# A change to a kernel

A Trainium2 kernel in raw Bass for eight cores. Each change is traced through the code before it is run; then its result is given, and at the end why.

## The inputs

From the reference program:

~~~python
D_MODEL = 1024
BATCH = 4
SEQ = 8192
DEPTH = 1
N_META = 16
GLA_HEADS = 4
GLA_DK = D_MODEL // 2
GLA_DV = D_MODEL
GLA_DKH = GLA_DK // GLA_HEADS
GLA_DVH = GLA_DV // GLA_HEADS
GLA_RANK = 16
GATE_TAU = 16.0
CHUNK = 64
META_PAD = CHUNK - N_META
CONF_CH = D_MODEL
CONF_K = 31
D_FF = 2816
FFN_K = 3
IN_WIDTHS = (GLA_DK, GLA_DK, GLA_DV, GLA_DV, GLA_RANK, 2 * CONF_CH, D_MODEL, D_MODEL)
N_IN = sum(IN_WIDTHS)
RMS_EPS = 1e-6
LN_EPS = 1e-5
def setup_inputs(seed: int = 0) -> dict:
    key = jax.random.key(seed)
    ks = jax.random.split(key, 24)
    nrm = lambda k, shape, s: jax.random.normal(k, shape, jnp.float32) * s
    return {
        "x": nrm(ks[0], (BATCH, SEQ, D_MODEL), 1.0),
        "meta_tokens": nrm(ks[1], (N_META, D_MODEL), 1.0),
        "norm_mix_g": 1.0 + nrm(ks[2], (DEPTH, D_MODEL), 0.02),
        "w_in": nrm(ks[3], (DEPTH, D_MODEL, N_IN), D_MODEL ** -0.5),
        "w_alpha_up": nrm(ks[4], (DEPTH, GLA_RANK, GLA_DK), GLA_RANK ** -0.5),
        "b_alpha": nrm(ks[5], (DEPTH, GLA_DK), 0.1),
        "gla_norm_g": 1.0 + nrm(ks[6], (DEPTH, GLA_DV), 0.02),
        "w_gla_o": nrm(ks[7], (DEPTH, GLA_DV, D_MODEL), GLA_DV ** -0.5),
        "conf_dw_w": nrm(ks[8], (DEPTH, CONF_K, CONF_CH), CONF_K ** -0.5),
        "conf_dw_b": nrm(ks[9], (DEPTH, CONF_CH), 0.02),
        "conf_ln_g": 1.0 + nrm(ks[10], (DEPTH, CONF_CH), 0.02),
        "conf_ln_b": nrm(ks[11], (DEPTH, CONF_CH), 0.02),
        "w_conf_o": nrm(ks[12], (DEPTH, CONF_CH, D_MODEL), CONF_CH ** -0.5),
        "w_out": nrm(ks[13], (DEPTH, D_MODEL, D_MODEL), D_MODEL ** -0.5),
        "norm_ffn_g": 1.0 + nrm(ks[14], (DEPTH, D_MODEL), 0.02),
        "w_up": nrm(ks[15], (DEPTH, D_MODEL, 2 * D_FF), D_MODEL ** -0.5),
        "ffn_dw_w": nrm(ks[16], (DEPTH, FFN_K, D_FF), FFN_K ** -0.5),
        "ffn_dw_b": nrm(ks[17], (DEPTH, D_FF), 0.02),
        "w_down": nrm(ks[18], (DEPTH, D_FF, D_MODEL), D_FF ** -0.5),
        "final_norm_g": 1.0 + nrm(ks[19], (D_MODEL,), 0.02),
    }
~~~

## The kernel

This version passes the check below. Parts that the changes do not touch are left out, as marked.

~~~python
import numpy as np
from contextlib import ExitStack
import concourse.bass as bass
import concourse.mybir as mybir
from concourse.bass_utils import run_bass_kernel_spmd
F32 = mybir.dt.float32
BF16 = mybir.dt.bfloat16
AF = mybir.ActivationFunctionType
ALU = mybir.AluOpType
D = 1024
NB = 3
TTM = NB * 128
DFF = 2816
NFC = DFF // 128
CK = 31
HALO = CK - 1
N_IN = 7184
RMS_EPS = 1e-6
LN_EPS = 1e-5
NSLOT = 5
NPE_TAPS = 29
NPSUM = 8
R_FG, R_G1, R_GG, R_CB, R_LG, R_LB, R_G2, R_CW, R_BA, R_FF = 0, 1, 2, 3, 4, 5, 6, 7, 38, 39
NROW = 64
class Bank:
    def __init__(self, b, n):
        self.b = b
        self.n = n
class Banks:
    def __init__(self):
        self.nxt = 0
        self.held = set()
        self.count = [0] * NPSUM
        self.at = {}
    def take(self, *name, hold=False):
        while self.nxt in self.held:
            self.nxt = (self.nxt + 1) % NPSUM
        b = self.nxt
        self.nxt = (b + 1) % NPSUM
        if hold:
            self.held.add(b)
        u = Bank(b, self.count[b])
        self.count[b] += 1
        self.at[name] = u
        return u
    def free(self, u):
        self.held.discard(u.b)
def build_program(npre_blocks, nfull_blocks):
    nc = bass.Bass("TRN2", target_bir_lowering=False)
    dt = lambda name, shape, dtype, kind: nc.dram_tensor(name, shape, dtype, kind=kind).ap()
# ... lines 51 to 71 left out
    def ws_piece(W, c0, ncols=256):
        return (W[:, c0:c0 + ncols].rearrange("(k p) j -> p k j", p=128), 8, ncols)
    def as_piece(W, k0, nk, c0):
        return (W[k0 * 128:(k0 + nk) * 128, c0:c0 + 512].rearrange("(k p) j -> p k j", p=128), nk, 512)
    def add(name, spec):
        pid[name] = len(pieces)
        pieces.append(spec)
# ... lines 79 to 109 left out
    NP = len(pieces)
    wsc = nc.dram_tensor("wsc", [NP, 128, 2048], BF16, kind="Internal").ap()
# ... lines 112 to 117 left out
    NPRE = len(pre_nb)
    assert nfull_blocks % NB == 0
    NFULL = nfull_blocks // NB
    nbs = pre_nb + [NB] * NFULL
    blk0 = [sum(nbs[:g]) for g in range(len(nbs) + 1)]
    order = [pid[n] for _ in range(NPRE) for n in pre_names] + [pid[n] for _ in range(NFULL) for n in full_names]
    with ExitStack() as stack:
        sb = lambda name, shape, dtype: stack.enter_context(nc.sbuf_tensor(name, shape, dtype))
        sem = lambda name: stack.enter_context(nc.semaphore(name))
        hb = [sb(f"hb{i}", [128, NB, D], F32) for i in range(2)]
        xn = sb("xn", [128, NB, D], BF16)
        Fm = [sb(f"Fm{i}", [128, 8, TTM], BF16) for i in range(2)]
# ... lines 130 to 155 left out
        identb = sb("identb", [128, 128], BF16)
# ... lines 157 to 162 left out
        st_ss = sb("st_ss", [128, 16], F32)
# ... lines 164 to 166 left out
        psb = [stack.enter_context(nc.psum_tensor(f"ps{i}", [128, 512], F32)) for i in range(NPSUM)]
        filled = [sem(f"filled{i}") for i in range(NPSUM)]
        drained = [sem(f"drained{i}") for i in range(NPSUM)]
# ... lines 170 to 183 left out
        ss_done = sem("ss_done")
        ln_done = sem("ln_done")
        rstd_done = sem("rstd_done")
        xn_pre = sem("xn_pre")
        xn_done = sem("xn_done")
# ... lines 189 to 213 left out
        P = Banks()
        U = P.at
        piece_free = []
        def actT(m):
            if m < 8:
                return sg1[:, m, :]
            if m < 16:
                return sg2[:, m - 8, :]
            if m < 20:
                return qt[:, m - 16, :]
            return kt[:, m - 20, :]
        def y32(c):
            return ebt[:, c, :] if c < 4 else enbt[:, c - 4, :]
        def cv(c, r_):
            return colv[:, c, r_:r_ + 1]
        def ffv(m, v_):
            s_, c = divmod(m, 8)
            return cv(c, R_FF + v_ * 3 + s_)
# ... lines 232 to 237 left out
        for v_ in range(4):
# ... lines 239 to 242 left out
        CST = 16 * (3 + len(vrows))
        def full(*name):
            u = U[name]
            return filled[u.b], u.n + 1
        def empty(*name):
            u = U[name]
            return drained[u.b], u.n + 1
        def S_new(blk, h):
            return (S_done, 2 * blk + h // 2 + 1) if h % 2 == 0 else empty('dS', blk, h // 2)
        def tensor_program(pe):
            seq = {'i': 0}
            def piece(name):
                i = seq['i']
                assert order[i] == pid[name], (name, i)
                seq['i'] = i + 1
                _, k, j = pieces[pid[name]]
                pe.wait_ge(piece_in[i % NSLOT], 16 * (i // NSLOT + 1))
                return wsl[i % NSLOT][:, 0:k * j].rearrange("p (k j) -> p k j", k=k)
            def take(*name, hold=False):
                u = P.take(*name, hold=hold)
                if u.n:
                    pe.wait_ge(drained[u.b], u.n)
                return u
            def wait_drained(*name):
                u = U[name]
                pe.wait_ge(drained[u.b], u.n + 1)
            def ws_matmul(u, wp, jc, src, TT):
                for k in range(8):
                    ins = pe.matmul(psb[u.b][:, 0:TT], wp[:, k, jc * 128:(jc + 1) * 128], src[:, k, 0:TT],
                                    start=(k == 0), stop=(k == 7))
                ins.then_inc(filled[u.b], 1)
            def ws_piece_done(u):
                piece_free.append((filled[u.b], u.n + 1))
            halves = {'n': 0}
            def as_group(tag, g, names, srcf, nb, nks):
                us = [take(*tag, b, hold=True) for b in range(nb)]
                kbase = 0
                for pi, nm in enumerate(names):
                    wp = piece(nm)
                    nk = nks[pi]
                    last = pi == len(names) - 1
                    for b in range(nb):
                        for kk in range(nk):
                            kc = kbase + kk
                            src = srcf(kc, b)
                            ins = pe.matmul(psb[us[b].b][:, 0:512], src[:, b * 128:(b + 1) * 128], wp[:, kk, :],
                                            start=(kc == 0), stop=(last and kk == nk - 1))
                        if last:
                            ins.then_inc(filled[us[b].b], 1)
                    if last:
                        piece_free.append((filled[us[-1].b], us[-1].n + 1))
                    else:
                        ins.then_inc(half_read, 1)
                        halves['n'] += 1
                        piece_free.append((half_read, halves['n']))
                    kbase += nk
                for u in us:
                    P.free(u)
            def transposes(tag, g, nb, ready):
                for b in range(nb):
                    u = take(tag, g, b)
                    s_, v_ = ready(b)
                    pe.wait_ge(s_, v_)
                    pst = psb[u.b][:, :].bitcast(BF16)
                    for c in range(8):
                        ins = pe.transpose(pst[:, c * 128:(c + 1) * 128], xn[:, b, c * 128:(c + 1) * 128], identb[:, :])
                    ins.then_inc(filled[u.b], 1)
            def alpha_and_k(g, TT, nb):
                wp = piece('alr')
                u = take('alr', g)
                for b in range(nb):
                    wait_drained('tru', g, b)
                for k in range(8):
                    ins = pe.matmul(psb[u.b][0:16, 0:TT], wp[:, k, 0:16], Fm[0][:, k, 0:TT],
                                    start=(k == 0), stop=(k == 7))
                ins.then_inc(filled[u.b], 1)
                ws_piece_done(u)
                if g == 0:
                    pe.wait_ge(wau_in, 16)
                wait_drained('alr', g)
                for h in range(4):
                    u = take('z', g, h)
                    pe.matmul(psb[u.b][:, 0:TT], wau[:, h * 128:(h + 1) * 128], alr_sb[:, 0:TT],
                              start=True, stop=True).then_inc(filled[u.b], 1)
                for i in range(2):
                    wp = piece(('k', i))
                    for jc in range(2):
                        u = take('k', g, 2 * i + jc)
                        ws_matmul(u, wp, jc, Fm[0], TT)
                    ws_piece_done(u)
            def v_proj(g, nb):
                for gg in range(2):
                    as_group(('v', g, gg), gg, [('v', gg, 0), ('v', gg, 1)], lambda kc, b: Fm[0][:, kc, :], nb, [4, 4])
            def kT_block(g, b):
                blk = blk0[g] + b
                u = take('kT', blk)
                pst = psb[u.b][:, :].bitcast(BF16)
                if b == 0:
                    for h in range(4):
                        wait_drained('k', g, h)
                for h in range(4):
                    ins = pe.transpose(pst[:, h * 128:(h + 1) * 128], kt[:, h, b * 128:(b + 1) * 128], identb[:, :])
                ins.then_inc(filled[u.b], 1)
            def state_block(g, b):
                blk = blk0[g] + b
                for hp in range(2):
                    u = take('dS', blk, hp)
                    if hp == 0:
                        wait_drained('kT', blk)
                        wait_drained('v', g, 0, b)
                        wait_drained('v', g, 1, b)
                    for hh in range(2):
                        h = 2 * hp + hh
                        ins = pe.matmul(psb[u.b][:, hh * 256:(hh + 1) * 256], kTs[:, b % 2, h * 128:(h + 1) * 128],
                                        vt[:, b, h * 256:(h + 1) * 256], start=True, stop=True)
                    ins.then_inc(filled[u.b], 1)
            pe.wait_ge(cst_in, CST)
            for c in range(8):
                u = take('vec', c)
                pe.transpose(psb[u.b][:, 0:NROW], vecs[0:NROW, 0, c * 128:(c + 1) * 128],
                             identf[0:NROW, 0:NROW]).then_inc(filled[u.b], 1)
            pe.wait_ge(identb_done, 1)
            for g in range(NPRE):
                nb = nbs[g]
                transposes('tru', g, nb, lambda b: (xn_pre, blk0[g] + b + 1))
                alpha_and_k(g, nb * 128, nb)
                v_proj(g, nb)
                for b in range(nb):
                    kT_block(g, b)
                    state_block(g, b)
            def head_transposes(ti):
                transposes('tru', NPRE + ti, NB, lambda b: (xn_done, 2 * NB * ti + b + 1))
            for ti in range(NFULL):
                g = NPRE + ti
                TT = TTM
                if ti == 0:
                    head_transposes(0)
                alpha_and_k(g, TT, NB)
# ... lines 381 to 403 left out
                def gla_scores(b):
                    sl = slice(b * 128, (b + 1) * 128)
                    u = take('sc', g, b)
                    if b == 0:
                        for h in range(4):
                            wait_drained('k', g, h)
                            wait_drained('q', g, h)
                    for h in range(4):
                        ins = pe.matmul(psb[u.b][:, h * 128:(h + 1) * 128], kt[:, h, sl], qt[:, h, sl],
                                        start=True, stop=True)
                    ins.then_inc(filled[u.b], 1)
                def gla_out(b):
                    sl = slice(b * 128, (b + 1) * 128)
                    blk = blk0[g] + b
                    us = [take('o', blk, 0, hold=True), take('o', blk, 1, hold=True)]
                    if blk:
                        pe.wait_ge(Sbf_done, 4 * blk)
                    wait_drained('sc', g, b)
                    wait_drained('v', g, 0, b)
                    wait_drained('v', g, 1, b)
                    for h in range(4):
                        u = us[h // 2]
                        oc = slice((h % 2) * 256, (h % 2 + 1) * 256)
                        pe.matmul(psb[u.b][:, oc], qt[:, h, sl], Sbf[:, h, :], start=True, stop=False)
                        ins = pe.matmul(psb[u.b][:, oc], sTs[:, b % 2, h * 128:(h + 1) * 128],
                                        vt[:, b, h * 256:(h + 1) * 256], start=False, stop=True)
                        if h % 2 == 1:
                            ins.then_inc(filled[u.b], 1)
                    state_block(g, b)
                    P.free(us[0])
                    P.free(us[1])
                gla_scores(0)
                kT_block(g, 0)
                for b in range(NB):
                    if b + 1 < NB:
                        gla_scores(b + 1)
                        kT_block(g, b + 1)
                    gla_out(b)
                transposes('trog', g, NB, lambda b: (drained[U['o', blk0[g] + b, 1].b], U['o', blk0[g] + b, 1].n + 1))
                um = take('mean', g, hold=True)
                uq = take('msq', g, hold=True)
                def stats_mm(c):
                    wait_drained('cv', g, c)
                    ins = pe.matmul(psb[um.b][:, 0:TT], onesb[:, :], ybf[:, c % 2, 0:TT], start=(c == 0), stop=(c == 7))
                    if c == 7:
                        ins.then_inc(filled[um.b], 1)
                    ins = pe.matmul(psb[uq.b][:, 0:TT], onesb[:, :], ysq[:, c % 2, 0:TT], start=(c == 0), stop=(c == 7))
                    if c == 7:
                        ins.then_inc(filled[uq.b], 1)
                    else:
                        ins.then_inc(stats_read, 1)
                if ti == 0:
                    pe.wait_ge(diag_done, 8 * NPE_TAPS)
                else:
                    pe.wait_ge(halo_done, ti)
                for c in range(8):
                    u = take('cv', g, c)
# ... lines 461 to 469 left out
                P.free(uq)
                for i in range(4):
                    wp = piece(('go', i))
                    for jc in range(2):
                        u = take('go', g, 2 * i + jc)
                        if i == 0 and jc == 0:
                            for b in range(NB):
                                wait_drained('trog', g, b)
                        ws_matmul(u, wp, jc, Fm[1], TT)
                    ws_piece_done(u)
                for i in range(4):
                    wp = piece(('co', i))
                    for jc in range(2):
                        u = take('co', g, 2 * i + jc)
                        if i == 0 and jc == 0:
                            pe.wait_ge(sc_done, 8 * ti + 8)
                        ws_matmul(u, wp, jc, Fm[0], TT)
                    ws_piece_done(u)
                def mg_src(kc, b):
                    if b == 0:
                        pe.wait_ge(mg_done, 8 * ti + kc + 1)
                    return Fm[1][:, kc, :]
                for gg in range(2):
                    as_group(('wo', g, gg), gg, [('wo', gg, 0), ('wo', gg, 1)], mg_src, NB, [4, 4])
                transposes('tru2', g, NB, lambda b: (xn_done, 2 * NB * ti + NB + b + 1))
                for i in range(11):
                    wp = piece(('ua', i))
                    if i == 0:
                        for b in range(NB):
                            wait_drained('tru2', g, b)
                    uas = []
                    for jc in range(2):
                        u = take('ua', g, 2 * i + jc, hold=True)
                        uas.append(u)
                        ws_matmul(u, wp, jc, Fm[0], TT)
                    ws_piece_done(u)
# ... lines 506 to 513 left out
                def act_src(kc, b):
                    if b == 0:
                        wait_drained('ub', g, kc)
                    return actT(kc)
# ... lines 518 to 520 left out
        def scalar_program(act):
            n = {'ss': 0, 'ln': 0, 'rstd': 0}
            def rstd_chain(ncols, dim, eps):
                act.activation(out=st_l[:, 0:ncols], in_=st_ss[:, 0:ncols], func=AF.Ln, scale=1.0 / dim,
                               bias=eps)._wait_ge(ss_done, n['ss']).then_inc(ln_done, 1)
                n['ln'] += 1
                act.activation(out=st_r[:, 0:ncols], in_=st_l[:, 0:ncols], func=AF.Exp,
                               scale=-0.5)._wait_ge(ln_done, n['ln']).then_inc(rstd_done, 1)
                n['rstd'] += 1
            def squares(hbuf, junk_of, nb, ready):
                for b in range(nb):
                    act.activation(out=junk_of(b), in_=hbuf[:, b, :], func=AF.Square,
                                   accum_out=st_ss[:, b:b + 1])._wait_ge(*ready(b)).then_inc(ss_done, 1)
                    n['ss'] += 1
            def scale_rows(hbuf, nb):
                for b in range(nb):
                    act.activation(out=xn[:, b, :], in_=hbuf[:, b, :], func=AF.Copy, scale=st_r[:, b:b + 1])._wait_ge(
                        rstd_done, n['rstd']).then_inc(xn_done, 1)
            def evict_transposes(tag, g, nb, grow, dst):
                for b in range(nb):
                    u = U[tag, g, b]
                    pst = psb[u.b][:, :].bitcast(BF16)
                    for c in range(8):
                        ins = act.activation(out=dst[:, c, b * 128:(b + 1) * 128], in_=pst[:, c * 128:(c + 1) * 128],
                                             func=AF.Copy, scale=cv(c, grow))
                        if c == 0:
                            ins._wait_ge(*full(tag, g, b))
                    ins.then_inc(drained[u.b], 1)
            def alpha(g, TT, nb, every):
                u = U['alr', g]
                act.activation(out=alr_sb[:, 0:TT], in_=psb[u.b][0:16, 0:TT],
                               func=AF.Copy)._wait_ge(*full('alr', g)).then_inc(drained[u.b], 1)
                if g == 0:
                    act.wait_ge(negb_done, 1)
                for h in range(4):
                    u = U['z', g, h]
                    if 4 * g + h >= 3:
                        act.wait_ge(scan_done, 4 * g + h - 2)
                    act.activation(out=a_e[:, h % 3, 0:TT], in_=psb[u.b][:, 0:TT], func=AF.Exp, scale=-1.0,
                                   bias=negb[:, h:h + 1])._wait_ge(*full('z', g, h)).then_inc(drained[u.b], 1)
                    act.activation(out=a_e[:, h % 3, 0:TT], in_=a_e[:, h % 3, 0:TT], func=AF.Ln,
                                   bias=1.0)._wait_ge(*empty('z', g, h)).then_inc(sp_ln, 1)
                    if every:
                        act.activation(out=ebt[:, h, 0:TT], in_=a_B[:, h % 2, 0:TT], func=AF.Exp,
                                       scale=-1.0 / 16)._wait_ge(scan_done, 4 * g + h + 1).then_inc(eb_done, 1)
                    else:
                        for b in range(nb):
                            c_ = b * 128 + 127
                            ins = act.activation(out=ebt[:, h, c_:c_ + 1], in_=a_B[:, h % 2, c_:c_ + 1],
                                                 func=AF.Exp, scale=-1.0 / 16)
                            if b == 0:
                                ins._wait_ge(scan_done, 4 * g + h + 1)
                        ins.then_inc(eb_done, 1)
                    act.activation(out=enbt[:, h, 0:TT], in_=a_B[:, h % 2, 0:TT], func=AF.Exp,
                                   scale=1.0 / 16).then_inc(enb_done, 1)
            def kT_evict(g, b):
                blk = blk0[g] + b
                u = U['kT', blk]
                if blk >= 2:
                    act.wait_ge(*full('dS', blk - 2, 1))
                act.activation(out=kTs[:, b % 2, :], in_=psb[u.b][:, :].bitcast(BF16)[:, 0:512],
                               func=AF.Copy)._wait_ge(*full('kT', blk)).then_inc(drained[u.b], 1)
            act.wait_ge(cst_in, CST)
            act.activation(out=identb[:, :], in_=identf[:, :], func=AF.Copy).then_inc(identb_done, 1)
            act.wait_ge(negb_done, 1)
            for g in range(NPRE):
                nb = nbs[g]
                def ready(b):
                    if g:
                        act.wait_ge(*full('tru', g - 1, nbs[g - 1] - 1))
                    return x_in[g % 2], 16 * (g // 2 + 1)
                squares(hb[g % 2], lambda b: xn[:, b, :], nb, ready)
                if g:
                    act.wait_ge(xn_pre, blk0[g])
                rstd_chain(nb, D, RMS_EPS)
                evict_transposes('tru', g, nb, R_G1, Fm[0])
                alpha(g, nb * 128, nb, False)
                for b in range(nb):
                    kT_evict(g, b)
            def head_norm(ti):
                g = NPRE + ti
                H = hb[g % 2]
                def ready(b):
                    if b == 0 and ti == 0:
                        act.wait_ge(*full('tru', g - 1, nbs[g - 1] - 1))
                        act.wait_ge(xn_pre, blk0[NPRE])
                    elif b == 0:
                        act.wait_ge(*full('tru2', g - 1, NB - 1))
                    return x_in[g % 2], 16 * (g // 2 + 1)
                squares(H, lambda b: xn[:, b, :], NB, ready)
                rstd_chain(NB, D, RMS_EPS)
                scale_rows(H, NB)
            for ti in range(NFULL):
                g = NPRE + ti
                TT = TTM
                H = hb[g % 2]
# ... lines 617 to 620 left out
                for gg in range(2):
                    for b in range(NB):
                        u = U['v', g, gg, b]
                        act.activation(out=vt[:, b, gg * 512:(gg + 1) * 512], in_=psb[u.b][:, 0:512],
                                       func=AF.Copy)._wait_ge(*full('v', g, gg, b)).then_inc(drained[u.b], 1)
                for gg in range(2):
                    for b in range(NB):
                        u = U['r', g, gg, b]
                        act.activation(out=rs[:, b, gg * 512:(gg + 1) * 512], in_=psb[u.b][:, 0:512],
                                       func=AF.Silu)._wait_ge(*full('r', g, gg, b)).then_inc(drained[u.b], 1)
                for c in range(8):
                    u = U['c2', g, c]
                    if c >= 2:
                        act.wait_ge(*empty('c1', g, c - 2))
                    act.activation(out=a_B[:, c % 2, 0:TT], in_=psb[u.b][:, 0:TT],
                                   func=AF.Sigmoid)._wait_ge(*full('c2', g, c)).then_inc(drained[u.b], 1)
                for nm, sg in (('gg', sg1), ('gc', sg2)):
                    for c in range(8):
                        u = U[nm, g, c]
                        act.activation(out=sg[:, c, 0:TT], in_=psb[u.b][:, 0:TT],
                                       func=AF.Sigmoid)._wait_ge(*full(nm, g, c)).then_inc(drained[u.b], 1)
                kT_evict(g, 0)
                for b in range(NB):
# ... lines 644 to 646 left out
                    for h in range(4):
                        if h % 2 == 0:
                            act.wait_ge(*full('o', blk, h // 2))
                        act.activation(out=Sbf[:, h, :], in_=S32[:, h, :],
                                       func=AF.Copy)._wait_ge(*S_new(blk, h)).then_inc(Sbf_done, 1)
                    for h in range(4):
                        u = U['o', blk, h // 2]
                        ins = act.activation(out=junk[:, :], in_=psb[u.b][:, (h % 2) * 256:(h % 2 + 1) * 256],
                                             func=AF.Square, accum_out=st_ss[:, h:h + 1])
                        ins._wait_ge(ss_done, n['ss']).then_inc(ss_done, 1)
                        n['ss'] += 1
                    if b:
# ... lines 659 to 661 left out
                for c in range(8):
# ... lines 663 to 668 left out
                    act.activation(out=ysq[:, c % 2, 0:TT], in_=psb[u.b][:, 0:TT], func=AF.Square,
                                   bias=cv(c, R_CB)).then_inc(drained[u.b], 1)
                um = U['mean', g]
                act.activation(out=a_e[:, 0, 0:TT], in_=psb[um.b][:, 0:TT],
                               func=AF.Copy)._wait_ge(*full('mean', g)).then_inc(mu_done, 1)
                act.activation(out=a_e[:, 2, 0:TT], in_=a_e[:, 1, 0:TT], func=AF.Ln,
                               bias=LN_EPS)._wait_ge(var_done, ti + 1).then_inc(lnv_done, 1)
                act.activation(out=psb[um.b][:, 0:TT], in_=a_e[:, 2, 0:TT], func=AF.Exp,
                               scale=-0.5)._wait_ge(lnv_done, ti + 1).then_inc(lrstd_done, 1)
                for c in range(8):
                    z_ = (z_done, 7 * ti + c + 1) if c < 7 else empty('msq', g)
                    act.activation(out=Fm[0][:, c, 0:TT], in_=mtmp[:, c % 2, 0:TT], func=AF.Silu, scale=cv(c, R_LG),
                                   bias=cv(c, R_LB))._wait_ge(*z_).then_inc(sc_done, 1)
                def ready2(b):
                    return empty('wo', g, 1, b)
# ... lines 684 to 689 left out
                for m in range(NFC):
                    if m >= 2:
                        act.wait_ge(*empty('ub', g, m - 2))
                    act.activation(out=a_B[:, m % 2, 0:TT], in_=a_e[:, m % 3, 0:TT],
                                   func=AF.Silu)._wait_ge(ff_done, 5 * (NFC * ti + m + 1)).then_inc(silu_done, 1)
                if ti + 1 < NFULL:
                    evict_transposes('tru', g + 1, NB, R_G1, Fm[0])
                squares(H, lambda b: rs[:, b, :], NB, lambda b: empty('dn', g, 1, b))
                rstd_chain(NB, D, RMS_EPS)
        def vector_program(dve):
# ... lines 700 to 713 left out
            for c in range(8):
                u = U['vec', c]
                dve.tensor_copy(colv[:, c, :], psb[u.b][:, 0:NROW])._wait_ge(*full('vec', c)).then_inc(drained[u.b], 1)
                dve.wait_ge(drained[u.b], u.n + 1)
            dve.tensor_scalar(negb[:, :], colv[:, 0:4, R_BA], -1.0, None, ALU.mult).then_inc(negb_done, 1)
            dve.wait_ge(zeros_done, 1)
            def scans(g, TT):
                for h in range(4):
                    if 4 * g + h >= 2:
                        dve.wait_ge(enb_done, 4 * g + h - 1)
                    dve.tensor_tensor_scan(a_B[:, h % 2, 0:TT], rmask[:, 0:TT], a_e[:, h % 3, 0:TT], 0.0,
                                           ALU.mult, ALU.add)._wait_ge(sp_ln, 4 * g + h + 1).then_inc(scan_done, 1)
            def k_evict(g, TT):
                for h in range(4):
                    u = U['k', g, h]
                    dve.wait_ge(enb_done, 4 * g + h + 1)
                    dve.tensor_tensor(kt[:, h, 0:TT], psb[u.b][:, 0:TT], enbt[:, h, 0:TT],
                                      ALU.mult)._wait_ge(*full('k', g, h)).then_inc(drained[u.b], 1)
            def state_block(g, b, pre):
                blk = blk0[g] + b
                for hp in range(2):
                    u = U['dS', blk, hp]
                    dve.wait_ge(*full('dS', blk, hp))
                    for hh in range(2):
                        h = 2 * hp + hh
                        el = ebt[:, h, b * 128 + 127:b * 128 + 128]
                        ins = dve.scalar_tensor_tensor(S32[:, h, :], psb[u.b][:, hh * 256:(hh + 1) * 256], el,
                                                       Sdec[:, h % 2, :], ALU.mult, ALU.add)
                        ins._wait_ge(Sdec_done, 4 * blk + h + 1)
                        if hh == 0:
                            ins.then_inc(S_done, 1)
                        else:
                            ins.then_inc(drained[u.b], 1)
                        if pre:
                            dve.tensor_copy(Sbf[:, h, :], S32[:, h, :])._wait_ge(*S_new(blk, h)).then_inc(Sbf_done, 1)
            for g in range(NPRE):
                nb = nbs[g]
                TT = nb * 128
                dve.wait_ge(rstd_done, g + 1)
                for b in range(nb):
                    dve.tensor_scalar(xn[:, b, :], hb[g % 2][:, b, :], st_r[:, b:b + 1], None,
                                      ALU.mult).then_inc(xn_pre, 1)
                scans(g, TT)
                k_evict(g, TT)
                for gg in range(2):
                    for b in range(nb):
                        u = U['v', g, gg, b]
                        dve.tensor_copy(vt[:, b, gg * 512:(gg + 1) * 512],
                                        psb[u.b][:, 0:512])._wait_ge(*full('v', g, gg, b)).then_inc(drained[u.b], 1)
                for b in range(nb):
                    state_block(g, b, True)
            for ti in range(NFULL):
                g = NPRE + ti
                TT = TTM
                H = hb[g % 2]
                base = NPRE + 1 + ti * 6
                scans(g, TT)
                k_evict(g, TT)
                for h in range(4):
                    u = U['q', g, h]
                    dve.wait_ge(eb_done, 4 * g + h + 1)
                    dve.scalar_tensor_tensor(qt[:, h, 0:TT], psb[u.b][:, 0:TT], 128.0 ** -0.5, ebt[:, h, 0:TT],
                                             ALU.mult, ALU.mult)._wait_ge(*full('q', g, h)).then_inc(drained[u.b], 1)
                if ti:
                    dve.wait_ge(halo_done, ti)
                for c in range(8):
                    u = U['c1', g, c]
                    dve.wait_ge(*empty('c2', g, c))
                    dve.tensor_tensor(cbuf[:, c, HALO:HALO + TT], psb[u.b][:, 0:TT], a_B[:, c % 2, 0:TT],
                                      ALU.mult)._wait_ge(*full('c1', g, c)).then_inc(drained[u.b], 1)
                def masked(b):
                    u = U['sc', g, b]
                    if b >= 2:
                        dve.wait_ge(*full('o', blk0[g] + b - 2, 1))
                    dve.tensor_tensor(sTs[:, b % 2, :], psb[u.b][:, 0:512], mask4[:, :],
                                      ALU.mult)._wait_ge(*full('sc', g, b)).then_inc(drained[u.b], 1)
                masked(0)
                for b in range(NB):
# ... lines 792 to 799 left out
                                                       psb[u.b][:, (h % 2) * 256:(h % 2 + 1) * 256], st_r[:, h:h + 1],
                                                       rs[:, b, h * 256:(h + 1) * 256], ALU.mult, ALU.mult)
                        if h == 0:
                            ins._wait_ge(rstd_done, base + b + 1)
                        if h % 2 == 1:
                            ins.then_inc(drained[u.b], 1)
                for c in range(8):
                    u = U['cv', g, c]
                    for j in range(NPE_TAPS, CK):
                        prev = (tap_done, (CK - NPE_TAPS) * (8 * ti + c) + j - NPE_TAPS) if j > NPE_TAPS else full('cv', g, c)
                        dve.scalar_tensor_tensor(psb[u.b][:, 0:TT], cbuf[:, c, j:j + TT], cv(c, R_CW + j),
                                                 psb[u.b][:, 0:TT], ALU.mult, ALU.add)._wait_ge(*prev).then_inc(tap_done, 1)
                um = U['mean', g]
                uq = U['msq', g]
                dve.tensor_tensor(a_e[:, 1, 0:TT], psb[um.b][:, 0:TT], a_e[:, 0, 0:TT],
                                  ALU.mult)._wait_ge(mu_done, ti + 1).then_inc(nmr_done, 1)
                dve.wait_ge(*full('msq', g))
                dve.tensor_tensor(a_e[:, 1, 0:TT], psb[uq.b][:, 0:TT], a_e[:, 1, 0:TT],
                                  ALU.subtract)._wait_ge(nmr_done, 2 * ti + 1).then_inc(var_done, 1)
                dve.scalar_tensor_tensor(psb[uq.b][:, 0:TT], a_e[:, 0, 0:TT], -1.0, psb[um.b][:, 0:TT],
                                         ALU.mult, ALU.mult)._wait_ge(lrstd_done, ti + 1).then_inc(nmr_done, 1)
                dve.wait_ge(nmr_done, 2 * ti + 2)
                for c in range(8):
# ... lines 823 to 829 left out
                for m in range(8):
                    u = U['go', g, m]
                    dve.tensor_tensor(sg1[:, m, 0:TT], psb[u.b][:, 0:TT], sg1[:, m, 0:TT],
                                      ALU.mult)._wait_ge(*full('go', g, m)).then_inc(drained[u.b], 1)
                for m in range(8):
                    u = U['co', g, m]
# ... lines 836 to 839 left out
                    dve.tensor_tensor(mtmp[:, m % 2, 0:TT], psb[u.b][:, 0:TT], sg2[:, m, 0:TT],
                                      ALU.mult)._wait_ge(*full('co', g, m)).then_inc(drained[u.b], 1)
                for gg in range(2):
                    for b in range(NB):
                        u = U['wo', g, gg, b]
                        dve.tensor_tensor(H[:, b, gg * 512:(gg + 1) * 512], psb[u.b][:, 0:512],
                                          H[:, b, gg * 512:(gg + 1) * 512],
                                          ALU.add)._wait_ge(*full('wo', g, gg, b)).then_inc(drained[u.b], 1)
                ff = 5 * NFC * ti
                for m in range(NFC):
                    ua = U['ua', g, m]
                    ub = U['ub', g, m]
                    A_ = a_e[:, m % 3, :]
                    pa = psb[ua.b]
                    if NFC * ti + m >= 3:
# ... lines 855 to 865 left out
                                             ALU.add)._wait_ge(ff_done, f0 + 4).then_inc(ff_done, 1)
                    dve.tensor_copy(fhalo[:, m, :], pa[:, TT - 2:TT])._wait_ge(
                        ff_done, f0 + 5).then_inc(drained[ua.b], 1)
                    dve.wait_ge(*full('ub', g, m))
                    dve.tensor_tensor(actT(m)[:, 0:TT], psb[ub.b][:, 0:TT], a_B[:, m % 2, 0:TT],
                                      ALU.mult)._wait_ge(silu_done, NFC * ti + m + 1).then_inc(drained[ub.b], 1)
                for gg in range(2):
                    for b in range(NB):
                        u = U['dn', g, gg, b]
                        dve.tensor_tensor(H[:, b, gg * 512:(gg + 1) * 512], psb[u.b][:, 0:512],
                                          H[:, b, gg * 512:(gg + 1) * 512],
                                          ALU.add)._wait_ge(*full('dn', g, gg, b)).then_inc(drained[u.b], 1)
                last = ti + 1 == NFULL
                for b in range(NB):
                    dve.scalar_tensor_tensor(H[:, b, :], H[:, b, :], st_r[:, b:b + 1], fgb[:, :], ALU.mult,
                                             ALU.mult)._wait_ge(rstd_done, base + (5 if last else 6)).then_inc(y_ready, 1)
        def gpsimd_program(pool):
            pool.dma_start(out=wau[:, :], in_=w_au[:, :]).then_inc(wau_in, 16)
            def cast(gi):
                for p_i, (src, k, j) in enumerate(pieces):
                    if cast_group[p_i] == gi:
                        pool.dma_start(out=wsc[p_i][:, 0:k * j].rearrange("p (k j) -> p k j", k=k),
                                       in_=src).then_inc(cast_done[gi], 16)
            taps = [(c, j) for c in range(8) for j in range(NPE_TAPS)]
            def diags(lo, hi):
                for c, j in taps[lo:hi]:
                    pool.tensor_scalar(diagR[:, c * NPE_TAPS + j, :], identb[:, :], cv(c, R_CW + j), 0.0, ALU.mult,
                                       ALU.add).then_inc(diag_done, 1)
            def decays(g, b):
                blk = blk0[g] + b
                for h in range(4):
                    el = ebt[:, h, b * 128 + 127:b * 128 + 128]
                    if b == 0:
                        pool.wait_ge(eb_done, 4 * g + h + 1)
                    if blk:
                        pool.wait_ge(*S_new(blk - 1, h))
                    ins = pool.tensor_scalar(Sdec[:, h % 2, :], S32[:, h, :], el, 0.0, ALU.mult, ALU.add)
                    if 4 * blk + h >= 2:
                        ins._wait_ge(*S_new(blk if h >= 2 else blk - 1, (h - 2) % 4))
                    ins.then_inc(Sdec_done, 1)
# ... lines 906 to 918 left out
            for ti in range(NFULL):
                g = NPRE + ti
                TT = TTM
# ... lines 922 to 936 left out
            def stream(upto):
                while st['i'] < min(upto, len(order)):
                    i = st['i']
                    p = order[i]
                    n_ = pieces[p][1] * pieces[p][2]
                    if i < NPRE * 7 or i < NPRE * 7 + NP:
                        sp.wait_ge(cast_done[cast_group[p]], cast_total[cast_group[p]])
                    if i >= NSLOT:
                        s_, v_ = piece_free[i - NSLOT]
                        sp.wait_ge(s_, v_)
                    sp.dma_start(out=wsl[i % NSLOT][:, 0:n_], in_=wsc[p][:, 0:n_]).then_inc(piece_in[i % NSLOT], 16)
                    st['i'] = i + 1
# ... lines 949 to 982 left out
            def _(e):
                tensor_program(e)
            @block.scalar
            def _(e):
                scalar_program(e)
            @block.vector
            def _(e):
                vector_program(e)
            @block.gpsimd
            def _(e):
                gpsimd_program(e)
            @block.sync
            def _(e):
                sync_program(e)
    return nc
NPRE_BLOCKS = 32
NFULL_BLOCKS = 33
_CACHE = {}
def make_core_inputs(inputs, npre, nfull, cores=None):
    x = np.asarray(inputs["x"], dtype=np.float32)
    B, S, _ = x.shape
# ... lines 1004 to 1029 left out
def kernel(**inputs):
    x = np.asarray(inputs["x"])
    B, S, _ = x.shape
# ... lines 1033 to 1046 left out
~~~

## The check

Each version is built for the chip and then run in the instruction-level simulator with its race detector on. The run must end, and the outputs must be finite and agree with the reference within bounds. A version can fail by a data race, a semaphore race, a deadlock, NaN or inf, wrong values, a read of memory that it has not written, or a refusal by the build. The simulator fills memory that was never written with NaN and refuses most reads of bytes that still belong to an earlier tile.

## Change 1, to the kernel above

~~~diff
--- before.py
+++ after.py
@@ -299,19 +299,20 @@
                 for u in us:
                     P.free(u)
             def transposes(tag, g, nb, ready):
-                for b in range(nb):
-                    u = take(tag, g, b)
-                    s_, v_ = ready(b)
-                    pe.wait_ge(s_, v_)
+                pe.wait_ge(*ready)
+                for cp in range(4):
+                    u = take(tag, g, cp)
                     pst = psb[u.b][:, :].bitcast(BF16)
-                    for c in range(8):
-                        ins = pe.transpose(pst[:, c * 128:(c + 1) * 128], xn[:, b, c * 128:(c + 1) * 128], identb[:, :])
+                    for c in (2 * cp, 2 * cp + 1):
+                        for b in range(nb):
+                            o_ = (c % 2) * TTM + b * 128
+                            ins = pe.transpose(pst[:, o_:o_ + 128], xn[:, b, c * 128:(c + 1) * 128], identb[:, :])
                     ins.then_inc(filled[u.b], 1)
             def alpha_and_k(g, TT, nb):
                 wp = piece('alr')
                 u = take('alr', g)
-                for b in range(nb):
-                    wait_drained('tru', g, b)
+                for cp in range(4):
+                    wait_drained('tru', g, cp)
                 for k in range(8):
                     ins = pe.matmul(psb[u.b][0:16, 0:TT], wp[:, k, 0:16], Fm[0][:, k, 0:TT],
                                     start=(k == 0), stop=(k == 7))
@@ -364,14 +365,14 @@
             pe.wait_ge(identb_done, 1)
             for g in range(NPRE):
                 nb = nbs[g]
-                transposes('tru', g, nb, lambda b: (xn_pre, blk0[g] + b + 1))
+                transposes('tru', g, nb, (xn_pre, blk0[g] + nb))
                 alpha_and_k(g, nb * 128, nb)
                 v_proj(g, nb)
                 for b in range(nb):
                     kT_block(g, b)
                     state_block(g, b)
             def head_transposes(ti):
-                transposes('tru', NPRE + ti, NB, lambda b: (xn_done, 2 * NB * ti + b + 1))
+                transposes('tru', NPRE + ti, NB, (xn_done, 2 * NB * ti + NB))
             for ti in range(NFULL):
                 g = NPRE + ti
                 TT = TTM
@@ -439,7 +440,8 @@
                         gla_scores(b + 1)
                         kT_block(g, b + 1)
                     gla_out(b)
-                transposes('trog', g, NB, lambda b: (drained[U['o', blk0[g] + b, 1].b], U['o', blk0[g] + b, 1].n + 1))
+                u = U['o', blk0[g] + NB - 1, 1]
+                transposes('trog', g, NB, (drained[u.b], u.n + 1))
                 um = take('mean', g, hold=True)
                 uq = take('msq', g, hold=True)
                 def stats_mm(c):
@@ -473,8 +475,8 @@
                     for jc in range(2):
                         u = take('go', g, 2 * i + jc)
                         if i == 0 and jc == 0:
-                            for b in range(NB):
-                                wait_drained('trog', g, b)
+                            for cp in range(4):
+                                wait_drained('trog', g, cp)
                         ws_matmul(u, wp, jc, Fm[1], TT)
                     ws_piece_done(u)
                 for i in range(4):
@@ -491,12 +493,12 @@
                     return Fm[1][:, kc, :]
                 for gg in range(2):
                     as_group(('wo', g, gg), gg, [('wo', gg, 0), ('wo', gg, 1)], mg_src, NB, [4, 4])
-                transposes('tru2', g, NB, lambda b: (xn_done, 2 * NB * ti + NB + b + 1))
+                transposes('tru2', g, NB, (xn_done, 2 * NB * ti + 2 * NB))
                 for i in range(11):
                     wp = piece(('ua', i))
                     if i == 0:
-                        for b in range(NB):
-                            wait_drained('tru2', g, b)
+                        for cp in range(4):
+                            wait_drained('tru2', g, cp)
                     uas = []
                     for jc in range(2):
                         u = take('ua', g, 2 * i + jc, hold=True)
@@ -529,23 +531,23 @@
                 n['rstd'] += 1
             def squares(hbuf, junk_of, nb, ready):
                 for b in range(nb):
+                    row_in = ready(b)
                     act.activation(out=junk_of(b), in_=hbuf[:, b, :], func=AF.Square,
-                                   accum_out=st_ss[:, b:b + 1])._wait_ge(*ready(b)).then_inc(ss_done, 1)
+                                   accum_out=st_ss[:, b:b + 1])._wait_ge(*row_in).then_inc(ss_done, 1)
                     n['ss'] += 1
             def scale_rows(hbuf, nb):
                 for b in range(nb):
                     act.activation(out=xn[:, b, :], in_=hbuf[:, b, :], func=AF.Copy, scale=st_r[:, b:b + 1])._wait_ge(
                         rstd_done, n['rstd']).then_inc(xn_done, 1)
             def evict_transposes(tag, g, nb, grow, dst):
-                for b in range(nb):
-                    u = U[tag, g, b]
+                n_ = nb * 128
+                for cp in (0, 2):
+                    u = U[tag, g, cp]
                     pst = psb[u.b][:, :].bitcast(BF16)
-                    for c in range(8):
-                        ins = act.activation(out=dst[:, c, b * 128:(b + 1) * 128], in_=pst[:, c * 128:(c + 1) * 128],
-                                             func=AF.Copy, scale=cv(c, grow))
-                        if c == 0:
-                            ins._wait_ge(*full(tag, g, b))
-                    ins.then_inc(drained[u.b], 1)
+                    act.activation(out=dst[:, 2 * cp, 0:n_], in_=pst[:, 0:n_], func=AF.Copy,
+                                   scale=cv(2 * cp, grow))._wait_ge(*full(tag, g, cp))
+                    act.activation(out=dst[:, 2 * cp + 1, 0:n_], in_=pst[:, TTM:TTM + n_], func=AF.Copy,
+                                   scale=cv(2 * cp + 1, grow)).then_inc(drained[u.b], 1)
             def alpha(g, TT, nb, every):
                 u = U['alr', g]
                 act.activation(out=alr_sb[:, 0:TT], in_=psb[u.b][0:16, 0:TT],
@@ -587,7 +589,7 @@
                 nb = nbs[g]
                 def ready(b):
                     if g:
-                        act.wait_ge(*full('tru', g - 1, nbs[g - 1] - 1))
+                        act.wait_ge(*full('tru', g - 1, 3))
                     return x_in[g % 2], 16 * (g // 2 + 1)
                 squares(hb[g % 2], lambda b: xn[:, b, :], nb, ready)
                 if g:
@@ -602,10 +604,10 @@
                 H = hb[g % 2]
                 def ready(b):
                     if b == 0 and ti == 0:
-                        act.wait_ge(*full('tru', g - 1, nbs[g - 1] - 1))
+                        act.wait_ge(*full('tru', g - 1, 3))
                         act.wait_ge(xn_pre, blk0[NPRE])
                     elif b == 0:
-                        act.wait_ge(*full('tru2', g - 1, NB - 1))
+                        act.wait_ge(*full('tru2', g - 1, 3))
                     return x_in[g % 2], 16 * (g // 2 + 1)
                 squares(H, lambda b: xn[:, b, :], NB, ready)
                 rstd_chain(NB, D, RMS_EPS)
@@ -717,6 +719,15 @@
                 dve.wait_ge(drained[u.b], u.n + 1)
             dve.tensor_scalar(negb[:, :], colv[:, 0:4, R_BA], -1.0, None, ALU.mult).then_inc(negb_done, 1)
             dve.wait_ge(zeros_done, 1)
+            def evict_transposes(tag, g, nb, grow, dst):
+                n_ = nb * 128
+                for cp in (1, 3):
+                    u = U[tag, g, cp]
+                    pst = psb[u.b][:, :].bitcast(BF16)
+                    dve.tensor_scalar(dst[:, 2 * cp, 0:n_], pst[:, 0:n_], cv(2 * cp, grow), None,
+                                      ALU.mult)._wait_ge(*full(tag, g, cp))
+                    dve.tensor_scalar(dst[:, 2 * cp + 1, 0:n_], pst[:, TTM:TTM + n_], cv(2 * cp + 1, grow), None,
+                                      ALU.mult).then_inc(drained[u.b], 1)
             def scans(g, TT):
                 for h in range(4):
                     if 4 * g + h >= 2:
@@ -753,6 +764,7 @@
                 for b in range(nb):
                     dve.tensor_scalar(xn[:, b, :], hb[g % 2][:, b, :], st_r[:, b:b + 1], None,
                                       ALU.mult).then_inc(xn_pre, 1)
+                evict_transposes('tru', g, nb, R_G1, Fm[0])
                 scans(g, TT)
                 k_evict(g, TT)
                 for gg in range(2):
@@ -767,6 +779,8 @@
                 TT = TTM
                 H = hb[g % 2]
                 base = NPRE + 1 + ti * 6
+                if ti == 0:
+                    evict_transposes('tru', g, NB, R_G1, Fm[0])
                 scans(g, TT)
                 k_evict(g, TT)
                 for h in range(4):
@@ -803,6 +817,7 @@
                             ins._wait_ge(rstd_done, base + b + 1)
                         if h % 2 == 1:
                             ins.then_inc(drained[u.b], 1)
+                evict_transposes('trog', g, NB, R_GG, Fm[1])
                 for c in range(8):
                     u = U['cv', g, c]
                     for j in range(NPE_TAPS, CK):
@@ -845,6 +860,7 @@
                         dve.tensor_tensor(H[:, b, gg * 512:(gg + 1) * 512], psb[u.b][:, 0:512],
                                           H[:, b, gg * 512:(gg + 1) * 512],
                                           ALU.add)._wait_ge(*full('wo', g, gg, b)).then_inc(drained[u.b], 1)
+                evict_transposes('tru2', g, NB, R_G2, Fm[0])
                 ff = 5 * NFC * ti
                 for m in range(NFC):
                     ua = U['ua', g, m]
@@ -869,6 +885,8 @@
                     dve.wait_ge(*full('ub', g, m))
                     dve.tensor_tensor(actT(m)[:, 0:TT], psb[ub.b][:, 0:TT], a_B[:, m % 2, 0:TT],
                                       ALU.mult)._wait_ge(silu_done, NFC * ti + m + 1).then_inc(drained[ub.b], 1)
+                if ti + 1 < NFULL:
+                    evict_transposes('tru', g + 1, NB, R_G1, Fm[0])
                 for gg in range(2):
                     for b in range(NB):
                         u = U['dn', g, gg, b]
~~~

### Trace

1. Diff, in order.
- `transposes`: loops over four chunk pairs `cp`, not over `nb` blocks. One bank per pair; columns `(c % 2) * TTM + b * 128`; one `ready` wait in front.
- `alpha_and_k`, `go`, `ua`: wait for drains of `cp` 0..3.
- Callers: `xn_pre`, `xn_done` and the `o` drain are waited for at the last block's value.
- `squares`: `ready(b)` is evaluated before the activation.
- ACT `evict_transposes`: pairs 0 and 2. New DVE `evict_transposes`: pairs 1 and 3.
- `full('tru', g-1, 3)` and `full('tru2', g-1, 3)` replace the last block's index.
- Five DVE calls: pre `tru`, first head `tru`, `trog`, `tru2`, next head `tru`.

2. Shapes. A bank viewed as BF16 has 1024 columns. For `cp`=0, c=0, b=0..2 write 0:384 and c=1 writes 384:768. For `cp`=3, c=6 and 7 do the same. The largest end is 384+256+128 = 768. Readers take `pst[:, 0:n_]` and `pst[:, TTM:TTM + n_]` with `n_ = nb * 128`. With nb=1 the written columns are 0:128 and 384:512, exactly those read. No unwritten column is read. A 1- or 2-byte transpose writes aligned 4-byte pairs when runs are even and start on 4 bytes, as the Trainium skill's PSUM page states; every start is a multiple of 256 bytes.

3. Coverage of the destination. ACT writes rows 2·0, 1, 4, 5; DVE writes rows 2, 3, 6, 7. Together these are all eight rows of `Fm`, disjoint between the engines. The row index and the `cv(c, grow)` scale use the same c. The values are the former ones.

4. Legality of the new DVE instruction: `dve.tensor_scalar(dst..., pst[:, 0:n_], cv(2 * cp, grow), None, ALU.mult)`. One PSUM input in BF16, one `[128,1]` pointer scalar in SBUF, output BF16 in SBUF. The PSUM page lets VectorE read any dtype at an element-aligned address, and the narrow-write rule concerns PSUM outputs only. `colv` is written by `dve.tensor_copy(colv[:, c, :], ...)`, each followed by `dve.wait_ge(drained[u.b], u.n + 1)`, before the first call. Legal and initialised.

5. Wait values. Pre: `xn_pre` rises by one per block, so `blk0[g] + nb` is group g complete. Full: `scale_rows` adds 3 for the head and 3 for the second norm, so with ti=0 the values are 3 and 6, with ti=1 9 and 12. `2*NB*ti + NB` and `2*NB*ti + 2*NB` agree. For `trog`, `U['o', blk0[g] + NB - 1, 1]` is drained by the h=3 write of block 2; VectorE is a strict FIFO and the earlier blocks' `xn` writes stand in front of it. The former code relied on one increment after h=3 covering h=2 in the same way. Closed.

6. Is the moved wait in `squares` able to block? Formerly the activation was emitted first and `act.wait_ge` inside `ready` landed behind it; now it precedes the write of `xn` as junk. In pre group g it waits for `full('tru', g-1, 3)`; PE issues that without needing anything ACT does after its own `evict_transposes('tru', g-1...)` and alpha, all earlier in ACT order. `xn_pre` at `blk0[NPRE]` is raised by DVE's pre loop before its evictions, using `rstd_done` already given. No cycle; the overwrite of `xn` is now ordered behind the last transpose, since pair 3 is PE's last.

7. Banks and drains. Each unit has one drain increment: ACT on the second activation of its pair, DVE on the second `tensor_scalar`. The other instruction of the pair precedes it on the same strict FIFO queue. PE refills a bank only after `pe.wait_ge(drained[u.b], u.n)`, so increments of one bank's semaphore by different engines are serialised by that wait and the next `filled`. ACT and DVE work in different banks, so no bank conflict arises between the evictions.

8. WAR on `Fm`. DVE's first write in a pair waits for `full(tag, g, cp)`. PE matmuls complete in program order (TensorE page), so `v` reads of `Fm[0]` in group g-1 are over before `tru` of g, `co` reads before `tru2`, and `wo` reads of `Fm[1]` before the next `trog`. The ACT writes of `Fm[0]` under `sc_done` were awaited by PE before `co`, so DVE's later writes are ordered behind them too. In reverse, ACT's Silu writes to `Fm[0]` wait on `z_done`, raised after DVE's tru evictions. Closed.

9. Deadlock, pre part. DVE for g: xn writes, evict pairs 1 and 3, scans. PE's four `tru` banks need drains of earlier units: `vec` for g=0, else `kT`, `dS`, `v` of g-1, all drained in ACT or DVE order before. ACT evicts pairs 0 and 2 with no dependence on scans. PE then passes its four waits. At ti=0 the same holds: `head_norm(0)` needs nothing from DVE after the pre loop. The first head's ACT call site for `tru` in the full part lies in lines left out, but the unchanged calls have the same signature.

10. Deadlock, `trog` and `tru2`. DVE's `trog` call follows the whole block loop, so every `o` is drained there; PE then issues the four transposes, and DVE reaches `cv` after pairs 1 and 3. ACT must evict pairs 0 and 2 in its left-out lines, as PE's `go` wait needs them. For `tru2`, DVE has drained all `wo` units, which ACT's `ready2` asks for, so `xn_done` comes and the transposes run. DVE then enters the `ua` loop. No wait of DVE here depends on a later DVE instruction.

11. Deadlock, next head. DVE runs `evict_transposes('tru', g + 1...)` before the `dn` adds. Does PE issue these four transposes before `dn`? The call lies in the left-out lines 506 to 513 or 518 to 520. If it followed both `dn` groups, six undrained `dn` banks plus four would exceed eight, and DVE would wait for ever on pair 3. In front of `dn`, after the `ub` matmuls, it is sound: PE needs only `ub` drains, done by then, and DVE reaches `dn` afterwards. ACT's unchanged order, this eviction before the `dn` squares, agrees with the latter placement, and eight lines fit the `ub` body plus a two-line conditional call. This is not shown outright; it stays as the residual risk.

12. Rotation. A fourth unit per transposition shifts later bank numbers. All uses go through `U`, and `mean`, `msq`, `ua`, `o` are held by name. With mean and msq held, `cv` still turns through six banks, and no constant printed names a bank. Left-out sync and gpsimd lines could index `tru` by block; no printed line does so.

13. Weighing. No fault is met in the printed lines. The riskiest new access is DVE's write into `Fm[0]` for the next group ahead of the `dn` adds; `._wait_ge(*full(tag, g, cp))` closes its data order, and the PE placement decides its progress. The forecast is a pass, with a hang as the alternative.

Verdict before the run: it passes the check (chance of passing: 83 in 100).

### Result

The version passed the check. It also gave the right result on a Trainium2 chip.

## Why change 1 passed

A near version failed with a data race:

~~~text
RaceCondition: Single-core race (core 0)
WRITE(xn) without proper synchronization with prior op READ(xn) which is PE instruction #2495, but this WRITE is only synchronized with PE instructions through #2494.
Prior Instruction I-3368 :  PE Matmult out=[dt.bfloat16@ps7_set:[[1024, 128], [1, 128]]] in=[dt.bfloat16@identb_set:[[128, 128], [1, 128]], dt.bfloat16@xn_set+768:[[3072, 128], [1, 128]]] start_tensor_calc=True stop_tensor_calc=True is_transpose=True tile_size=(128, 128) tile_position=(0, 0) 
[cut]
~~~

From that version to this one:

~~~diff
--- before.py
+++ after.py
@@ -532,6 +532,7 @@
             def squares(hbuf, junk_of, nb, ready):
                 for b in range(nb):
+                    row_in = ready(b)
                     act.activation(out=junk_of(b), in_=hbuf[:, b, :], func=AF.Square,
-                                   accum_out=st_ss[:, b:b + 1])._wait_ge(*ready(b)).then_inc(ss_done, 1)
+                                   accum_out=st_ss[:, b:b + 1])._wait_ge(*row_in).then_inc(ss_done, 1)
                     n['ss'] += 1
             def scale_rows(hbuf, nb):
~~~

The easiest place to break was the write of `xn` by `squares`. Before the change ACT evicted every block, so its own `full(tag, g, b)` waits covered all transposes. Now ACT evicts pairs 0 and 2; DVE takes 1 and 3, so ACT's last such wait reaches only through pair 2. PE's pair 3 may still be reading `xn`.

The needed wait sits inside `ready`. In the near version `._wait_ge(*ready(b))` is evaluated after `act.activation(...)` has been emitted, so `act.wait_ge(*full('tru2', g - 1, 3))` lands behind the activation it should guard. `row_in = ready(b)` puts it in front. The rule comes from the code: Python's evaluation order fixes the queue order.

The message fits: `xn_set+768`, written to the start of `ps7`, is c=6, b=0, the first transpose of pair 3. The write is synchronised through #2494, which fits pair 2's last transpose, and lacks #2495. The writer is not named, but the repair moves only the waits emitted inside `ready`, which leaves `head_norm`'s block 0 square after `tru2`. In the pre-pass, and for `head_norm(0)`, ACT has already waited for `full('alr', ...)`, a matmul that PE issues after the transposes and, by the TensorE page, completes in order.

The trace in hindsight. The forecast was right. Step 6 decided it: it saw that the wait formerly "landed behind" the activation and now precedes the `xn` write, with pair 3 as PE's last. Step 11's "PE needs only `ub` drains" is incomplete: the transposes also wait for `xn_done`, which ACT's `scale_rows` raises, and the passing run shows that this wait is met. Step 13 named another access, the early `Fm[0]` write, as the riskiest; the near run shows the `xn` overwrite was the fragile one. Step 11 rested on left-out lines and a guess about line counts; its arithmetic, six `dn` banks plus four over eight, holds, and the passing run settles that the transposes do not stall behind `dn`. Step 10's left-out ACT `trog` eviction and step 12's unseen indexing are settled for these runs as well.

To carry over. When evictions are split between two engines, recheck which engine's waits used to protect the source buffer's next overwrite. Check also that a wait emitted inside an argument of `._wait_ge(...)` comes before the instruction it must guard.
